# A change to a kernel

A Trainium2 kernel in Tile for eight cores. Each change is traced through the code before it is run; then its result is given, and at the end why.

## The inputs

From the reference program:

~~~python
D_MODEL = 1024
BATCH = 1
SEQ = 1024
DEPTH = 1
D_MIX = D_MODEL
W_A = D_MIX // 2
HA_HEAD_DIM = 128
HA_HEADS = W_A // HA_HEAD_DIM
W_B = D_MIX - W_A
HB_HEAD_DIM = 64
HB_HEADS = W_B // HB_HEAD_DIM
HGRN_CHUNK = 64
DECAY_LORA = max(32, int(round(1.8 * W_B ** 0.5 / 32)) * 32)
AAA_LORA = max(32, int(round(1.8 * W_B ** 0.5 / 32)) * 32)
GATE_LORA = max(32, int(round(0.6 * W_B ** 0.8 / 32)) * 32)
N_HGRN_COLS = 4 * W_A
N_RWKV_COLS = 3 * W_B + DECAY_LORA + AAA_LORA + GATE_LORA
D_IN_PROJ = N_HGRN_COLS + N_RWKV_COLS
D_FF = ((8 * D_MODEL // 3 + 255) // 256) * 256
NORM_EPS = 1e-6
RWKV_GN_EPS = 64e-5
L2_EPS = 1e-12
kernel_name = 'hybrid_hgrn2_rwkv7_macaron'
_first_inputs = setup_float32
~~~

The reference program's inputs, by name, type and shape, before any split over the cores:

~~~text
x: bfloat16 [1, 1024, 1024]
ffn1_norm: bfloat16 [1, 1024]
ffn1_w_gate: bfloat16 [1, 1024, 2816]
ffn1_w_up: bfloat16 [1, 1024, 2816]
ffn1_w_down: bfloat16 [1, 2816, 1024]
mix_norm: bfloat16 [1, 1024]
w_in: bfloat16 [1, 1024, 3744]
hgrn_lb_logits: bfloat16 [2, 512]
hgrn_out_norm: bfloat16 [1, 512]
rwkv_shift_mu: bfloat16 [1, 1696]
rwkv_w0: bfloat16 [1, 512]
rwkv_w2: bfloat16 [1, 32, 512]
rwkv_a0: bfloat16 [1, 512]
rwkv_a2: bfloat16 [1, 32, 512]
rwkv_g2: bfloat16 [1, 96, 512]
rwkv_k_k: bfloat16 [1, 512]
rwkv_k_a: bfloat16 [1, 512]
rwkv_r_k: bfloat16 [1, 8, 64]
rwkv_gn_w: bfloat16 [1, 512]
rwkv_gn_b: bfloat16 [1, 512]
w_out: bfloat16 [1, 1024, 1024]
ffn2_norm: bfloat16 [1, 1024]
ffn2_w_gate: bfloat16 [1, 1024, 2816]
ffn2_w_up: bfloat16 [1, 1024, 2816]
ffn2_w_down: bfloat16 [1, 2816, 1024]
final_norm: bfloat16 [1024]
~~~

## The kernel

This version passes the check below. Parts that the changes do not touch are left out, as marked.

~~~python
from contextlib import ExitStack
import ml_dtypes
import numpy as np
import concourse.bass as bass
import concourse.tile as tile
from concourse import mybir
_N_CORES = 8
C3 = ("core_a", "core_b", "hbm")
BF = mybir.dt.bfloat16
F32 = mybir.dt.float32
AF = mybir.ActivationFunctionType
OP = mybir.AluOpType
G8 = [list(range(8))]
EM05 = 0.6065306597126334
def input_shard_spec() -> dict[str, tuple]:
    return {
        "x": (None, C3, None),
        "ffn1_w_gate": (None, None, C3),
        "ffn1_w_up": (None, None, C3),
        "ffn1_w_down": (None, C3, None),
        "hgrn_lb_logits": (None, ("core_a", "core_b")),
        "rwkv_w0": (None, C3),
        "rwkv_w2": (None, None, C3),
        "rwkv_a0": (None, C3),
        "rwkv_a2": (None, None, C3),
        "rwkv_k_k": (None, C3),
        "rwkv_k_a": (None, C3),
        "rwkv_r_k": (None, C3, None),
        "rwkv_gn_w": (None, C3),
        "rwkv_gn_b": (None, C3),
    }
def _tables():
    i = np.arange(128)
    same = (i[:, None] // 64) == (i[None, :] // 64)
    out = [np.eye(128), np.where(same, 1.0, 0.0)]
    c = np.arange(64)[None, :]
    sl = (i % 64)[:, None]
    for l in range(1, 7):
        b, h = 1 << l, 1 << (l - 1)
        m = (sl // b == c // b) & ((sl // h) % 2 == 0) & ((c // h) % 2 == 1)
        out.append(m.astype(np.float64))
    strict = (c > sl).astype(np.float64)
    incl = (c >= sl).astype(np.float64)
    tail = np.concatenate([strict, incl, strict, incl], axis=1)
    return np.concatenate(out + [tail], axis=1).astype(ml_dtypes.bfloat16)
def kernel(tc: tile.TileContext, ins: dict, outs: list) -> None:
    nc = tc.nc
    V, S, P, T = nc.vector, nc.scalar, nc.gpsimd, nc.tensor
    out = outs[0]
    def bc(ap, axis, n):
        a = ap.unsqueeze(axis)
        sh = list(a.shape)
        sh[axis] = n
        return a.to_broadcast(sh)
    pid_s = nc.sync.partition_id()
    pid_g = nc.gpsimd.partition_id()
    pid_v = nc.vector.partition_id()
    with (
        tc.sbuf_pool(name="W", bufs=1) as W,
        tc.psum_pool(name="PS", bufs=1) as pp,
    ):
        def bank():
            return pp.tile([128, 512], F32, name="b", tag="b", bufs=4)
        def hbank():
            return pp.tile([128, 512], F32, name="h", tag="h", bufs=2)
        def anybank(i):
            return hbank() if i % 3 == 2 else bank()
        tab_np = _tables()
        NT = tab_np.shape[1]
        tab = W.tile([128, NT], BF, name="tab")
        tab_d = nc.inline_tensor(tab_np, name="tabs")
        nc.scalar.dma_start(out=tab[:, 0:128], in_=tab_d[:, 0:128])
        ident = tab[:, 0:128]
        onesbd = tab[:, 128:256]
        mlT = [tab[:, 256 + 64 * k: 320 + 64 * k] for k in range(6)]
        msc = tab[:, 640:896]
        prow = W.tile([12, 128], BF, name="prow")
        nrow = W.tile([28, 128], BF, name="nrow")
        V.memset(prow[:], 0.0)
        w2f = W.tile([128, 128], BF, name="w2f")
        a2f = W.tile([128, 128], BF, name="a2f")
        P.memset(w2f[:], 0.0)
        P.memset(a2f[:], 0.0)
        def nrow_dma(eng, i, nm):
            eng.dma_start(out=nrow[8 * i:min(8 * i + 8, 28), :], in_=ins[nm].rearrange("o (k p) -> (o k) p", p=128))
        nrow_dma(nc.scalar, 0, "ffn1_norm")
        gcol = W.tile([128, 28], F32, name="gcol")
        nh = W.tile([128, 8], F32, name="nh")
        V.memset(nh[:], -0.5)
        x1 = W.tile([128, 1024], F32, name="x1")
        hall = W.tile([128, 8, 1032], BF, name="hall", tag="hall")
        P.memset(hall[:, :, 0:8], 0.0)
        hown = W.tile([128, 8, 136], BF, name="hown")
        wi_q = W.tile([128, 8, 128], BF, name="wi_q", tag="wi_q")
        wi_f = W.tile([128, 8, 128], BF, name="wi_f", tag="wi_f")
        wvi = W.tile([128, 8, 128], BF, name="wvi")
        wvm = W.tile([128, 8, 64], BF, name="wvm")
        muv = W.tile([128, 64], BF, name="muv")
        omv = W.tile([128, 64], F32, name="omv")
        wi_r = W.tile([128, 8, 64], BF, name="wi_r")
        wi_k = W.tile([128, 8, 64], BF, name="wi_k")
        wi_lo = W.tile([128, 8, 64], BF, name="wi_lo")
        wi_gl = W.tile([128, 8, 96], BF, name="wi_gl")
        g2 = W.tile([96, 512], BF, name="g2")
        wg2 = W.tile([128, 8, 2816], BF, name="wg2")
        wu2 = W.tile([128, 3, 2816], BF, name="wu2")
        oall = W.tile([128, 8, 128], BF, name="oall")
        orc = W.tile([128, 8, 128], BF, name="orc")
        ga = W.tile([128, 512], BF, name="ga")
        gb = W.tile([128, 512], BF, name="gb")
        small = W.tile([128, 64], F32, name="small")
        prm = W.tile([128, 24], F32, name="prm")
        rkb = W.tile([128, 1], BF, name="rkb")
        gnw = W.tile([128, 64], BF, name="gnw")
        gnb = W.tile([128, 64], BF, name="gnb")
        def rstd_of(dst, ss, n, scale, eps, scr):
            V.tensor_scalar(out=scr, in0=ss, scalar1=scale, scalar2=eps, op0=OP.mult, op1=OP.add)
            P.tensor_tensor(out=dst, in0=scr, in1=nh[:, 0:n], op=OP.pow)
        epc = W.tile([128, 4], F32, name="epc")
        for i, v in enumerate((1e-6, 64e-5, 1e-30, -0.6931471805599453)):
            V.memset(epc[:, i:i + 1], v)
        EPS = {1e-6: 0, 64e-5: 1}
        def rstd_act(dst, ss, scale, scr, eps=1e-6, after=None):
            with ExitStack() as es:
                if after is not None:
                    es.enter_context(tc.issue_after(after.ins))
                S.activation(out=scr, in_=ss, func=AF.Ln, scale=scale, bias=epc[:, EPS[eps]:EPS[eps] + 1])
                S.activation(out=dst, in_=scr, func=AF.Exp, scale=-0.5)
        wg2r = ins["ffn2_w_gate"].rearrange("o (k p) n -> p (o k) n", p=128)
        wu2r = ins["ffn2_w_up"].rearrange("o (k p) n -> p (o k) n", p=128)
        wd2r = ins["ffn2_w_down"].rearrange("o (k p) n -> p (o k) n", p=128)
        woutr = ins["w_out"].rearrange("o (k p) n -> p (o k) n", p=128)
        def wsl(c0, n, pid=None, step=0):
            a = ins["w_in"].rearrange("o (k p) n -> p (o k) n", p=128)
            if pid is None:
                return a[:, :, c0:c0 + n]
            return a[:, :, bass.ds(c0 + pid * step, n)]
        with tc.sbuf_pool(name="P1", bufs=1) as A:
            wg1 = A.tile([128, 8, 352], BF, name="wg1")
            wu1 = A.tile([128, 8, 352], BF, name="wu1")
            wd1 = A.tile([128, 3, 1024], BF, name="wd1")
            xo = A.tile([128, 1024], BF, name="xo")
            nc.sync.dma_start(out=xo[:], in_=ins["x"][0])
            nc.sync.dma_start(out=wg1[:], in_=ins["ffn1_w_gate"].rearrange("o (k p) n -> p (o k) n", p=128))
            nc.sync.dma_start(out=wu1[:], in_=ins["ffn1_w_up"].rearrange("o (k p) n -> p (o k) n", p=128))
            for i, nm in enumerate(("mix_norm", "ffn2_norm", "hgrn_out_norm")):
                nrow_dma(nc.sync, i + 1, nm)
            wi_ga = A.tile([128, 8, 512], BF, name="wi_ga")
            wdr = ins["ffn1_w_down"]
            def load(dst, src):
                corner = dst[0:1, 0, 0:1] if len(dst.shape) == 3 else dst[0:1, 0:1]
                V.memset(corner, 0.0)
                nc.sync.dma_start(out=dst, in_=src)
            def prefetch(step):
                if step == 0:
                    load(wd1[:, 0:2, :], wdr[0, 0:256, :].rearrange("(k p) n -> p k n", p=128))
                    load(wd1[0:96, 2, :], wdr[0, 256:352, :])
                    load(wi_ga[:], wsl(1536, 512))
                elif step == 1:
                    load(wi_k[:], wsl(2560, 64, pid_s, 64))
                    load(wi_r[:], wsl(2048, 64, pid_s, 64))
                    load(wvi[:, :, 0:64], wsl(3072, 64, pid_s, 64))
                    load(wi_lo[:], wsl(3584, 64))
                    load(wi_f[:], wsl(512, 128, pid_s // 2, 128))
                    load(wi_q[:], wsl(0, 128, pid_s // 2, 128))
                    load(wvi[:, :, 64:128], wsl(1024, 64, pid_s, 64))
                    load(wi_gl[:], wsl(3648, 96))
                    load(g2[:], ins["rwkv_g2"][0])
                elif step < 4:
                    q = step - 2
                    load(wg2[:, 2 * q:2 * q + 2, :], wg2r[:, 2 * q:2 * q + 2, :])
                elif step == 6:
                    for q in (2, 3):
                        load(wg2[:, 2 * q:2 * q + 2, :], wg2r[:, 2 * q:2 * q + 2, :])
                    load(wu2[:, 0:2, :], wu2r[:, 0:2, :])
                    load(wu2[:, 2, :], wu2r[:, 2, :])
            aT = A.tile([128, 3, 1024], BF, name="aT")
            dg = A.tile([128, 128], BF, name="dg")
            def gather(src, gcol0):
                with tc.collective(replica_groups=G8, shared_outs=[hall[:]], sems=2) as cc:
                    for hh in range(2):
                        ps = bank()
                        for k4 in range(4):
                            kd = 4 * hh + k4
                            T.matmul(ps[:, k4 * 128:(k4 + 1) * 128], src[:, kd * 128:(kd + 1) * 128], dg[:], start=True, stop=True)
                        ks = slice(4 * hh, 4 * hh + 4)
                        V.tensor_tensor(out=hown[:, ks, 8:136], in0=ps[:].rearrange("p (k t) -> p k t", k=4), in1=bc(gcol[:, gcol0 + 4 * hh:gcol0 + 4 + 4 * hh], 2, 128), op=OP.mult)
                        inc = cc.remote_dma_broadcast_einops(hall[:, ks, 8:1032], hown[:, ks, 8:136], remote_sem=cc.sems[hh], repeat="R P K F -> S P K (R F)")
                        cc.wait_inc(cc.sems[hh], inc, acquire=[hall[:, ks, :]])
            S.preload_act_table_set("natural_log_exp_and_others")
            jk = A.tile([128, 1024], BF, name="jk", tag="jk", bufs=2)
            S.activation(out=jk[:, 0:512], in_=xo[:, 0:512], func=AF.Square, accum_out=small[:, 0:1])
            V.scalar_tensor_tensor(out=jk[:, 512:1024], in0=xo[:, 512:1024], scalar=1.0, in1=xo[:, 512:1024], op0=OP.mult, op1=OP.mult, accum_out=small[:, 1:2])
            V.tensor_tensor(out=small[:, 2:3], in0=small[:, 0:1], in1=small[:, 1:2], op=OP.add)
            rstd_act(small[:, 4:5], small[:, 2:3], 1.0 / 1024, small[:, 3:4])
            dgi = V.tensor_scalar(out=dg[:], in0=ident, scalar1=small[:, 4:5], scalar2=None, op0=OP.mult)
            ps = bank()
            T.matmul(ps[:, 0:8], nrow[0:8, :], ident[0:8, 0:8], start=True, stop=True)
            with tc.issue_after(dgi.ins):
                V.tensor_copy(gcol[:, 0:8], ps[:, 0:8])
            gather(xo, 0)
            mu = ins["rwkv_shift_mu"]
            pdma = tc.keep_in_program_order(P.dma_start(out=prow[0:3, 0:64], in_=mu[0, 0:1536].rearrange("(c h n) -> c h n", c=3, h=8)[:, bass.ds(pid_g, 1), :].rearrange("c o n -> c (o n)")))
            with tc.issue_after(pdma.ins):
                P.dma_start(out=tab[:, 128:NT], in_=tab_d[:, 128:NT])
                P.dma_start(out=prow[9:11, :], in_=ins["hgrn_lb_logits"][:, :])
                for c, nm in ((3, "rwkv_w0"), (4, "rwkv_a0"), (5, "rwkv_k_k"), (6, "rwkv_k_a")):
# ... lines 208 to 211 left out
                for p in range(2):
                    sl = slice(64 * p, 64 * p + 64)
                    P.dma_start(out=w2f[64 * p:64 * p + 32, sl], in_=ins["rwkv_w2"][0])
                    P.dma_start(out=a2f[64 * p + 32:64 * p + 64, sl], in_=ins["rwkv_a2"][0])
                P.dma_start(out=muv[:], in_=mu[:, bass.ds(pid_g * 64 + 1024, 64)].to_broadcast([128, 64]))
                P.dma_start(out=gnw[:], in_=ins["rwkv_gn_w"][:, :].to_broadcast([128, 64]))
                P.dma_start(out=gnb[:], in_=ins["rwkv_gn_b"][:, :].to_broadcast([128, 64]))
            def gu(ps, w, m, h, kds):
                mm = 128 if m < 2 else 96
                for kd in kds:
                    T.matmul(ps[0:mm, :], w[:, kd, m * 128:m * 128 + mm], hall[:, kd, 8 + h * 512:520 + h * 512], start=(kd == 0), stop=(kd == 7))
            def glu(pg, pu, m, h):
                mm = 128 if m < 2 else 96
                sg = A.tile([128, 512], BF, name="sg", tag="sg", bufs=2)
                si = S.activation(out=sg[0:mm, :], in_=pg[0:mm, :], func=AF.Silu)
                gi = V.tensor_tensor(out=aT[0:mm, m, h * 512:(h + 1) * 512], in0=sg[0:mm, :], in1=pu[0:mm, :], op=OP.mult)
                with tc.issue_after(gi.ins):
                    prefetch(3 * h + m)
# ... lines 230 to 241 left out
            part = A.tile([128, 8, 1024], BF, name="part")
            recv = A.tile([128, 8, 1024], BF, name="recv")
# ... lines 244 to 264 left out
            PIECES = ((0, 512), (512, 256), (768, 256))
            ci = 0
            with tc.collective(replica_groups=G8, shared_outs=[recv[:]], sems=3) as cc:
                for pi, (c0, n) in enumerate(PIECES):
                    per = 512 // n
                    for t2 in range(8 // per):
# ... lines 271 to 280 left out
                        else:
                            V.tensor_copy(dst, src)
                    inc = cc.remote_dma_broadcast_einops(recv[:, :, c0:c0 + n], part[:, :, c0:c0 + n], remote_sem=cc.sems[pi], rearrange="R P S F -> S P R F")
                    cc.wait_inc(cc.sems[pi], inc, acquire=[recv[:, :, c0:c0 + n]])
            x1b = A.tile([128, 1024], BF, name="x1b")
            for pi, (c0, n) in enumerate(PIECES):
                cs = slice(c0, c0 + n)
                ps = bank()
                for r in range(8):
                    T.matmul(ps[:, 0:n], ident, recv[:, r, cs], start=(r == 0), stop=(r == 7))
                V.scalar_tensor_tensor(out=x1[:, cs], in0=ps[:, 0:n], scalar=0.5, in1=xo[:, cs], op0=OP.mult, op1=OP.add)
                jk = A.tile([128, 1024], BF, name="jk", tag="jk", bufs=2)
                S.activation(out=jk[:, 0:n], in_=x1[:, cs], func=AF.Square, accum_out=small[:, 32 + pi:33 + pi])
                V.tensor_copy(x1b[:, cs], x1[:, cs])
            V.tensor_reduce(out=small[:, 36:37], in_=small[:, 32:35], axis=mybir.AxisListType.X, op=OP.add)
            rstd_of(small[:, 38:39], small[:, 36:37], 1, 1.0 / 1024, 1e-6, small[:, 37:38])
            V.tensor_scalar(out=dg[:], in0=ident, scalar1=small[:, 38:39], scalar2=None, op0=OP.mult)
            gather(x1b, 8)
            ps = bank()
            for kd in range(8):
                T.matmul(ps[:], hown[:, kd, 8:136], wi_ga[:, kd, :], start=(kd == 0), stop=(kd == 7))
            tga = A.tile([128, 512], F32, name="tga")
# ... lines 303 to 305 left out
        with tc.sbuf_pool(name="M", bufs=1, reuse_waits="tile") as M:
            etag = {"lox": "e0", "rn": "e0", "lw": "e1", "cP": "e2", "DI": "e2", "eX": "eX2", "oa": "ysb", "osq": "yt"}
            flat = lambda t: t[:].rearrange("p j t -> p (j t)")
            def e32(nm, shape=(8, 64)):
                return M.tile([128] + list(shape), F32, name=nm, tag=etag.get(nm, nm))
            def b1(nm):
                return M.tile([128, 8, 64], BF, name=nm, tag=nm)
            def b2(nm, tag=None, bufs=1):
                return M.tile([128, 8, 128], BF, name=nm, tag=tag or nm, bufs=bufs)
            def behind(*insts):
                st = ExitStack()
                for i in insts:
                    st.enter_context(tc.issue_after(i.ins))
                return st
            def psl(p):
                return slice(64 * p, 64 * p + 64)
            rmask = M.tile([128, 16, 64], BF, name="rmask", tag="rmask")
            P.memset(rmask[:], 1.0)
            P.memset(rmask[:, :, 0:1], 0.0)
            id64 = M.tile([128, 64], F32, name="id64")
            id64b = M.tile([128, 64], BF, name="id64b")
# ... lines 327 to 329 left out
            SC = M.tile([128, 8, 4, 64], BF, name="SC", tag="SC")
            GS = [slice(0, 4), slice(4, 8)]
# ... lines 332 to 365 left out
            def vi_part(ps, g, kds, after, js=range(4)):
                for j4 in js:
                    t0 = 8 + 128 * (4 * g + j4)
                    for kd in kds:
                        with behind(after):
                            T.matmul(ps[:, j4 * 128:(j4 + 1) * 128], hall[:, kd, t0:t0 + 128], wvi[:, kd, :], start=(kd == 0), stop=False, skip_group_check=True)
                            m = T.matmul(ps[:, j4 * 128:j4 * 128 + 64], hall[:, kd, t0 - 1:t0 + 127], wvm[:, kd, :], start=False, stop=(kd == 7), skip_group_check=True)
                return m
            def mix(pss, c, dst):
                om = 15 if c == 8 else 12 + c
                tmp = M.tile([128, 8, 64], F32, name="mixt", tag="mixt", bufs=2)
                for half in range(2):
                    o = pss[half]
                    hs = slice(4 * half, 4 * half + 4)
                    S.activation(out=tmp[:, hs, :], in_=o[:, :, 1:65], func=AF.Copy, scale=prm[:, om:om + 1])
                    V.scalar_tensor_tensor(out=dst[:, hs, :], in0=o[:, :, 0:64], scalar=prm[:, c:c + 1], in1=tmp[:, hs, :], op0=OP.mult, op1=OP.add)
# ... lines 382 to 400 left out
            sq = M.tile([128, 512], BF, name="sq", tag="sq")
# ... lines 402 to 412 left out
            def proj_vi(g, after, ps=None):
                if ps is None:
                    ps = hbank()
                vi_part(ps, g, range(8), after)
                S.copy(vti[:, 4 * g:4 * g + 4, :], ps[:].rearrange("p (j t) -> p j t", j=4))
# ... lines 418 to 433 left out
            AR = M.tile([128, 8, 2, 64], BF, name="AR", tag="AR")
            bh, kh, bp, kp, rk2 = (b1(n) for n in ("bh", "kh", "bp", "kp", "rk2"))
            DI = e32("DI")
# ... lines 437 to 439 left out
            def mmc(stat, mov, js, n=64):
                ps = bank()
                for p in range(2):
                    sl = psl(p)
                    for q, j in enumerate(js):
                        lastmm[0] = T.matmul(ps[sl, q * n:(q + 1) * n], stat(sl, j), mov(sl, j), start=True, stop=True, skip_group_check=True)
                return ps[:, 0:n * len(js)].rearrange("p (j t) -> p j t", t=n)
            GJ = (range(0, 4), range(4, 8))
            J8 = range(8)
            def scores_rb():
                ps = mmc(lambda sl, j: bh[sl, j, :], lambda sl, j: AR[sl, j, 1, :], J8)
                V.tensor_tensor(out=SC[:, :, 1, :], in0=ps, in1=bc(msc4[:, 1], 1, 8), op=OP.mult)
            def scores_k(g):
                ps = mmc(lambda sl, j: kh[sl, j, :], lambda sl, j: AR[sl, j].rearrange("p a t -> p (a t)"), GJ[g], 128)
                V.tensor_tensor(out=SC[:, GS[g], 2:4, :], in0=ps.rearrange("p j (m t) -> p j m t", m=2), in1=bc(msc4[:, 2:4], 1, 4), op=OP.mult)
            def tokmaj(src, dst):
                S.copy(dst, mmc(src, lambda sl, j: id64b[sl, :], J8))
            def sq64(nm, tag=None, bufs=1):
                return M.tile([128, 8, 64], BF, name=nm, tag=tag or nm, bufs=bufs)
# ... lines 459 to 481 left out
            def proj(wt, half):
                ps = hbank()
                for kd in range(8):
                    with behind(ar):
                        T.matmul(ps[:], wt[:, kd, :], hall[:, kd, 8 + 512 * half:8 + 512 * half + 512], start=(kd == 0), stop=(kd == 7))
                return ps[:]
            hg = M.tile([128, 4, 16, 64], F32, name="hg", tag="hg")
            thf, lf, hb, qs = hg[:, 0], hg[:, 1], hg[:, 2], hg[:, 3]
            fl = lambda t: t.rearrange("p n t -> p (n t)")
            HSL = [slice(0, 8), slice(8, 16)]
# ... lines 492 to 495 left out
            RH = M.tile([128, 8, 2, 64], BF, name="RH", tag="kx")
            bpt, kpt = b1("bpt"), b1("kpt")
            cb = M.tile([128, 8], F32, name="cb")
# ... lines 499 to 506 left out
                    anc[l, "V"] = V.tensor_tensor(out=Xp[:, GS[g]], in0=px, in1=bc(id64b[:], 1, 4), op=OP.add)
# ... lines 508 to 526 left out
            for half in range(2):
                ps = proj(wi_q, half)
                tq = M.tile([128, 512], F32, name="tq", tag="mixt", bufs=2)
                with behind(elast):
                    tl = S.activation(out=tq[:], in_=ps, func=AF.Tanh, scale=0.5)
                V.scalar_tensor_tensor(out=fl(qs[:, HSL[half]]), in0=tq[:], scalar=1.0, in1=ps, op0=OP.add, op1=OP.mult)
            P.tensor_copy(hown[:, :, 7:8], hall[:, :, bass.ds(pid_g * 128 + 7, 1)])
            ps = hbank()
            for kd in range(8):
                with behind(ar):
                    T.matmul(ps[0:96, 0:129], wi_gl[:, kd, :], hown[:, kd, 7:136], start=(kd == 0), stop=(kd == 7))
            gl = M.tile([96, 128], F32, name="gl")
            glb = M.tile([96, 128], BF, name="glb")
# ... lines 540 to 559 left out
            UZ = M.tile([128, 8, 2, 64], BF, name="UZ", tag="rx")
# ... lines 561 to 564 left out
            MT, ST = b1("MT"), b1("ST")
            QT = sq64("QT", "asig")
            P.memset(ST[0:64, 0, :], 0.0)
            anc["M", "V"] = V.tensor_tensor(out=MT[:], in0=mmc(lambda sl, j: UZ[sl, j, 1], lambda sl, j: bpt[sl, j], J8), in1=DI[:], op=OP.add)
            pn = pp.tile([128, 2, 512], F32, name="pn", tag="pn", bufs=1)
# ... lines 570 to 594 left out
            with behind(pre2, anc[2, "A"], anc[2, "V"]):
                hex_ = M.tile([128, 3, 16], F32, name="hex")
                qh = M.tile([128, 16, 64], BF, name="qh", tag="qh")
                khh = M.tile([128, 16, 64], BF, name="khh", tag="khh")
                for hs in HSL:
                    S.activation(out=fl(lf[:, hs]), in_=fl(thf[:, hs]), func=AF.Ln, scale=prm[:, 20:21], bias=prm[:, 21:22])
                    S.activation(out=fl(thf[:, hs]), in_=fl(thf[:, hs]), func=AF.Identity, scale=prm[:, 19:20], bias=prm[:, 19:20])
            for h, (va, aa, vb) in enumerate(((anc[2, "V"], anc[4, "A"], anc[5, "V"]), (anc[4, "V"], anc["U", "A"], anc["M", "V"]))):
                hs = HSL[h]
                with behind(va):
                    V.tensor_tensor_scan(out=fl(hb[:, hs]), data0=rmask[:, hs].rearrange("p n t -> p (n t)"), data1=fl(lf[:, hs]), initial=0.0, op0=OP.mult, op1=OP.add)
                    V.tensor_copy(hex_[:, 0, hs], hb[:, hs, 32])
                    P.tensor_tensor(out=hb[:, hs], in0=hb[:, hs], in1=bc(hex_[:, 0, hs], 2, 64), op=OP.subtract)
                    P.tensor_copy(hex_[:, 2, hs], hb[:, hs, 63])
                    P.tensor_tensor(out=hex_[:, 1, hs], in0=hex_[:, 2, hs], in1=hex_[:, 0, hs], op=OP.add)
                with behind(aa, vb):
                    S.activation(out=fl(lf[:, hs]), in_=fl(hb[:, hs]), func=AF.Exp, scale=-1.0)
                    V.tensor_tensor(out=fl(khh[:, hs]), in0=fl(thf[:, hs]), in1=fl(lf[:, hs]), op=OP.mult)
                    S.activation(out=fl(hb[:, hs]), in_=fl(hb[:, hs]), func=AF.Exp)
                    V.scalar_tensor_tensor(out=fl(qh[:, hs]), in0=fl(qs[:, hs]), scalar=0.5, in1=fl(hb[:, hs]), op0=OP.mult, op1=OP.mult)
            with behind(anc["U", "A"]):
                S.activation(out=hex_[:], in_=hex_[:], func=AF.Exp)
            with behind(anc["U", "P"], anc["U", "A"]):
                ktm = b2("ktm")
                for g in range(2):
                    ps = hbank()
                    for j4 in range(4):
                        j = 4 * g + j4
                        T.matmul(ps[:, j4 * 128:(j4 + 1) * 128], khh[:, 2 * j:2 * j + 2, :].rearrange("p n t -> p (n t)"), ident, start=True, stop=True, skip_group_check=True)
                    S.copy(ktm[:, GS[g]], ps[:].rearrange("p (j t) -> p j t", j=4))
                SH = sq64("SH")
                P.memset(SH[:, :, 0:32], 0.0)
                ps = hbank()
                for j in range(8):
                    for p in range(2):
                        n = 2 * j + p
                        for sb in range(2):
                            r0 = 64 * p + 32 * sb
                            T.matmul(ps[r0:r0 + 32, j * 64 + 32 * sb:(j + 1) * 64], khh[:, n, 32 * sb:32 * sb + 32], qh[:, n, 32 * sb:64], start=True, stop=True, skip_group_check=True)
                psv = ps[:].rearrange("p (j t) -> p j t", j=8)
                V.tensor_tensor(out=SH[:, :, 32:64], in0=psv[:, :, 32:64], in1=bc(msc[:, 96:128], 1, 8), op=OP.mult)
                for rs in (slice(0, 32), slice(64, 96)):
                    V.tensor_tensor(out=SH[rs, :, 0:32], in0=psv[rs, :, 0:32], in1=bc(msc[rs, 64:96], 1, 8), op=OP.mult)
            with behind(anc["U", "A"], anc["Q", "V"]):
                us = hg[:, 0].rearrange("p a b -> p (a b)").rearrange("p (v n) -> p v n", n=16)
                dm = hg[:, 1].rearrange("p a b -> p (a b)").rearrange("p (v n) -> p v n", n=16)
                sc_ = hg[:, 3].rearrange("p a b -> p (a b)").rearrange("p (v n) -> p v n", n=16)
                P.tensor_copy(dm, bc(hex_[:, 1, :], 1, 64))
                P.memset(dm[:, :, 0:1], 0.0)
                for p in range(2):
                    sl = psl(p)
                    pu = (hbank, bank)[p]()
                    for j in range(8):
                        T.matmul(pu[:, j * 64:(j + 1) * 64], ktm[sl, j, :], vi[sl, j], start=True, stop=True, skip_group_check=True)
                    V.tensor_tensor(out=us[:, :, p:16:2].rearrange("p v j -> p j v"), in0=pu[:].rearrange("p (j v) -> p j v", j=8), in1=bc(hex_[:, 2, p:16:2], 2, 64), op=OP.mult)
                sp = M.tile([128, 16, 64], BF, name="sp", tag="sp")
                for v in (slice(0, 32), slice(32, 64)):
                    lastscan = V.tensor_tensor_scan(out=fl(sc_[:, v]), data0=fl(dm[:, v]), data1=fl(us[:, v]), initial=0.0, op0=OP.mult, op1=OP.add)
                    anc["S", "V"] = lastscan
                    P.tensor_tensor(out=sp[:, 1:16, v], in0=sc_[:, v, 0:15].rearrange("p v n -> p n v"), in1=bc(hex_[:, 0, 1:16], 2, 32), op=OP.mult)
                P.memset(sp[:, 0, :], 0.0)
            with behind(anc["Y", 1], anc["C", "A"]):
                po = hbank()
                for p in range(2):
                    sl = psl(p)
                    for j in range(8):
                        T.matmul(po[sl, j * 64:(j + 1) * 64], SH[sl, j, :], vi[sl, j], start=(j == 0), stop=False, skip_group_check=True)
                for p in range(2):
                    for j in range(8):
                        T.matmul(po[psl(p), j * 64:(j + 1) * 64], qh[:, 2 * j + p], sp[:, 2 * j + p], start=False, stop=True, skip_group_check=True)
                S.copy(oall[:, :, 0:64], po[:].rearrange("p (j t) -> p j t", j=8))
            ps = hbank()
            with behind(anc["U", "P"], anc["C", "A"]):
                T.matmul(ps[:], glb[:], g2[:], start=True, stop=True)
                S.copy(gb[:], ps[:])
            st = M.tile([128, 6, 8], F32, name="st")
            ysb = e32("ysb")
            ysq = M.tile([128, 2, 4, 64], F32, name="ysq", tag="sq")
            for g in range(2):
                gs = GS[g]
                yv = pys[g][:, 0:256].rearrange("p (j t) -> p j t", j=4)
                S.activation(out=ysq[:, g], in_=yv, func=AF.Square)
                with behind(anc["S", "V"]):
                    V.tensor_reduce(out=st[:, 0, gs], in_=yv, axis=mybir.AxisListType.X, op=OP.add)
                    V.scalar_tensor_tensor(out=st[:, 1, gs], in0=st[:, 0, gs], scalar=-1.0 / 64, in1=st[:, 0, gs], op0=OP.mult, op1=OP.mult)
                    V.tensor_reduce(out=st[:, 2, gs], in_=ysq[:, g], axis=mybir.AxisListType.X, op=OP.add)
                    V.tensor_tensor(out=st[:, 2, gs], in0=st[:, 2, gs], in1=st[:, 1, gs], op=OP.add)
                    rstd_act(st[:, 4, gs], st[:, 2, gs], 1.0 / 64, st[:, 3, gs], eps=64e-5, after=pre2)
                    V.scalar_tensor_tensor(out=ysb[:, gs], in0=bc(st[:, 0, gs], 2, 64), scalar=-1.0 / 64, in1=yv, op0=OP.mult, op1=OP.add)
                    V.tensor_tensor(out=ysb[:, gs], in0=ysb[:, gs], in1=bc(gnw[:], 1, 4), op=OP.mult)
                    V.tensor_tensor(out=ysb[:, gs], in0=ysb[:, gs], in1=bc(st[:, 4, gs], 2, 64), op=OP.mult)
                    anc["O", "V"] = V.tensor_tensor(out=oall[:, gs, 64:128], in0=ysb[:, gs], in1=bon[:, gs], op=OP.add)
            with tc.collective(replica_groups=G8, shared_outs=[orc[:]], sems=2) as cc:
                for a in range(2):
                    cs = slice(64 * a, 64 * a + 64)
                    inc = cc.remote_dma_broadcast_einops(orc[:, :, cs], oall[:, :, cs], remote_sem=cc.sems[a], rearrange="R P S F -> S P R F")
                    cc.wait_inc(cc.sems[a], inc, acquire=[orc[:, :, cs]])
            CH = 1024
            early = [(W, "wi_f", 1), (W, "wi_q", 1), (M, "eN", 1), (M, "k2", 1), (M, "mixt", 2), (M, "mixt", 2), (M, "eX2", 1), (M, "e0", 1), (M, "e1", 1)]
            wu = [[wu2[:, k, q * CH:min((q + 1) * CH, 2816)] for q in range(3)] for k in range(3)]
            hl = W.tile([128, 8256], BF, name="hl", tag="hall")
            for k in range(2):
                nc.sync.dma_start(out=hl[:, 2816 * k:2816 * k + 2816], in_=wu2r[:, 3 + k, :])
                wu.append([hl[:, 2816 * k + q * CH:2816 * k + min((q + 1) * CH, 2816)] for q in range(3)])
            for k in range(5, 8):
                row = []
                for q in range(3):
                    pl, tg, nb = early.pop(0)
                    n = min(CH, 2816 - q * CH)
                    t = pl.tile([128, CH], BF, name=f"wu{k}_{q}", tag=tg, bufs=nb)
                    nc.sync.dma_start(out=t[:, 0:n], in_=wu2r[:, k, q * CH:q * CH + n])
                    row.append(t[:, 0:n])
                wu.append(row)
            wo = []
            for k, (tg, nb) in enumerate([("eP", 1), ("eC", 1), ("kkr", 1), ("bt", 1), ("Xp", 2), ("Xp", 2), ("TT", 2), ("TT", 2)]):
                t = M.tile([128, CH], BF, name=f"wo{k}", tag=tg, bufs=nb)
                nc.sync.dma_start(out=t[:], in_=woutr[:, k, :])
                wo.append(t)
            oT = hl[:, 5632:6656].rearrange("p (k t) -> p k t", k=8)
            x2b = hl[:, 6656:7680]
            wd = []
            with behind(anc["O", "V"]):
                for k, (tg, nb) in enumerate([("RR", 2), ("RR", 2), ("kx", 1), ("rx", 1), ("asig", 1), ("e2", 1), ("AR", 1), ("rmask", 1), ("khh", 1), ("qh", 1), ("ktm", 1), ("SH", 1), ("sp", 1)]):
                    t = M.tile([128, CH], BF, name=f"wd{k}", tag=tg, bufs=nb)
                    load(t[:], wd2r[:, k, :])
                    wd.append(t)
                hgl = M.tile([128, 8192], BF, name="hgl", tag="hg")
                fng, oc = hgl[:, 6144:7168], hgl[:, 7168:8192]
                scl = M.tile([128, 4096], BF, name="scl", tag="SC")
                h3 = scl[:, 3072:4096].rearrange("p (k t) -> p k t", k=8)
                for k in range(13, 22):
                    t = hgl[:, CH * (k - 13):CH * (k - 12)] if k < 19 else scl[:, CH * (k - 19):CH * (k - 18)]
                    load(t, wd2r[:, k, :])
                    wd.append(t)
                load(fng, ins["final_norm"][:].unsqueeze(0).to_broadcast([128, 1024]))
            s2 = M.tile([128, 4, 8], F32, name="s2")
            oa, osq = e32("oa"), e32("osq")
            V.tensor_copy(oa[:], orc[:, :, 0:64])
            S.activation(out=flat(osq), in_=flat(oa), func=AF.Square)
            V.tensor_reduce(out=s2[:, 0, 0:4], in_=osq[:].rearrange("p (h b) v -> p h (b v)", b=2), axis=mybir.AxisListType.X, op=OP.add)
            rstd_act(s2[:, 2, 0:4], s2[:, 0, 0:4], 1.0 / 128, s2[:, 1, 0:4], after=pre2)
            for h in range(4):
                V.scalar_tensor_tensor(out=oc[:, 128 * h:128 * h + 128], in0=oa[:, 2 * h:2 * h + 2, :].rearrange("p b v -> p (b v)"), scalar=s2[:, 2, h:h + 1], in1=ga[:, 128 * h:128 * h + 128], op0=OP.mult, op1=OP.mult)
            V.tensor_tensor(out=oc[:, 512:1024].rearrange("p (r v) -> p r v", r=8), in0=orc[:, :, 64:128], in1=gb[:].rearrange("p (r v) -> p r v", r=8), op=OP.mult)
            for hh in range(2):
                ps = bank()
                for k4 in range(4):
                    kd = 4 * hh + k4
                    T.matmul(ps[:, k4 * 128:(k4 + 1) * 128], oc[:, kd * 128:(kd + 1) * 128], ident, start=True, stop=True)
                if hh == 0:
                    V.tensor_tensor(out=oT[:, 0:4, :], in0=ps[:].rearrange("p (k t) -> p k t", k=4), in1=bc(gcol[:, 24:28], 2, 128), op=OP.mult)
                else:
                    S.copy(oT[:, 4:8, :], ps[:].rearrange("p (k t) -> p k t", k=4))
            pw = [bank(), bank()]
            for kds in (range(4), range(4, 8)):
                for dh in range(2):
                    for kd in kds:
                        T.matmul(pw[dh][:], oT[:, kd, :], wo[kd][:, 512 * dh:512 * dh + 512], start=(kd == 0), stop=(kd == 7))
            for dh in range(2):
                ds = slice(512 * dh, 512 * dh + 512)
                V.tensor_tensor(out=x2b[:, ds], in0=pw[dh][:], in1=x1[:, ds], op=OP.add)
                V.tensor_tensor(out=x1[:, ds], in0=pw[dh][:], in1=x1[:, ds], op=OP.add)
                jb = hbank()
                S.activation(out=jb[:], in_=x1[:, ds], func=AF.Square, accum_out=small[:, 40 + dh:41 + dh])
            V.tensor_tensor(out=small[:, 42:43], in0=small[:, 40:41], in1=small[:, 41:42], op=OP.add)
            rstd_act(small[:, 44:45], small[:, 42:43], 1.0 / 1024, small[:, 43:44], after=pre2)
            rs2 = small[:, 44:45]
            for hh in range(2):
                ps = bank()
                for k4 in range(4):
                    kd = 4 * hh + k4
                    T.matmul(ps[:, k4 * 128:(k4 + 1) * 128], x2b[:, kd * 128:(kd + 1) * 128], ident, start=True, stop=True)
                V.tensor_tensor(out=h3[:, 4 * hh:4 * hh + 4, :], in0=ps[:].rearrange("p (k t) -> p k t", k=4), in1=bc(gcol[:, 16 + 4 * hh:20 + 4 * hh], 2, 128), op=OP.mult)
            K1 = ("lob", "lot", "bh", "kh", "bp", "kp", "rk2", "bpt", "kpt", "vti", "MT", "ST")
            a2T = []
            for c in range(6):
                n = 512 if c < 5 else 256
                pg, pu = bank(), bank()
                c0 = 512 * (c % 2)
                for kd in range(8):
                    T.matmul(pg[:, 0:n], h3[:, kd, :], wg2[:, kd, c * 512:c * 512 + n], start=(kd == 0), stop=(kd == 7))
                for kd in range(8):
                    T.matmul(pu[:, 0:n], h3[:, kd, :], wu[kd][c // 2][:, c0:c0 + n], start=(kd == 0), stop=(kd == 7))
                sg = M.tile([128, 512], F32, name="sg2", tag=("ysb", "yt")[c % 2])
                S.activation(out=sg[:, 0:n], in_=pg[:, 0:n], func=AF.Silu, scale=rs2)
                act = M.tile([128, 512], BF, name="act", tag=K1[2 * c])
                V.scalar_tensor_tensor(out=act[:, 0:n], in0=pu[:, 0:n], scalar=rs2, in1=sg[:, 0:n], op0=OP.mult, op1=OP.mult)
                ps = hbank()
                for q in range(n // 128):
                    T.matmul(ps[:, q * 128:(q + 1) * 128], act[:, q * 128:(q + 1) * 128], ident, start=True, stop=True)
                at = M.tile([128, 4, 128], BF, name="at", tag=K1[2 * c + 1])
                S.copy(at[:, 0:n // 128, :].rearrange("p k t -> p (k t)"), ps[:, 0:n])
                a2T += [at[:, q, :] for q in range(n // 128)]
            for dh in range(2):
                ds = slice(512 * dh, 512 * dh + 512)
                ps = bank()
                for k in range(22):
                    T.matmul(ps[:], a2T[k], wd[k][:, ds], start=(k == 0), stop=(k == 21))
                V.scalar_tensor_tensor(out=x1[:, ds], in0=ps[:], scalar=0.5, in1=x1[:, ds], op0=OP.mult, op1=OP.add)
                jb = hbank()
                S.activation(out=jb[:], in_=x1[:, ds], func=AF.Square, accum_out=small[:, 48 + dh:49 + dh])
            V.tensor_tensor(out=small[:, 50:51], in0=small[:, 48:49], in1=small[:, 49:50], op=OP.add)
            rstd_of(small[:, 52:53], small[:, 50:51], 1, 1.0 / 1024, 1e-6, small[:, 51:52])
            og = W.tile([128, 8, 1024], BF, name="og", tag="hall")
            outr = out.rearrange("b (r p) n -> p (b r) n", p=128)
            with tc.collective(replica_groups=G8, shared_outs=[og[:]], sems=2) as cc:
                for dh in range(2):
                    ds = slice(512 * dh, 512 * dh + 512)
                    V.scalar_tensor_tensor(out=oc[:, ds], in0=x1[:, ds], scalar=small[:, 52:53], in1=fng[:, ds], op0=OP.mult, op1=OP.mult)
                    inc = cc.remote_dma_broadcast_einops(og[:, :, ds], oc[:, ds], remote_sem=cc.sems[dh], repeat="R P F -> S P R F")
                    cc.wait_inc(cc.sems[dh], inc, acquire=[og[:, :, ds]])
            for dh in range(2):
                ds = slice(512 * dh, 512 * dh + 512)
                nc.sync.dma_start(out=outr[:, :, ds], in_=og[:, :, ds])
~~~

## The check

Each version is built for the chip and then run in the instruction-level simulator with its race detector on. The run must end, and the outputs must be finite and agree with the reference within bounds. A version can fail by a data race, a semaphore race, a deadlock, NaN or inf, wrong values, a read of memory that it has not written, or a refusal by the build. The simulator fills memory that was never written with NaN and refuses most reads of bytes that still belong to an earlier tile. Tile gives a tile its slot at its first write; tiles of one tag take their slots in the order in which the code first writes them, while other ready work may be reordered; a deadlock over slots is found when the kernel is built. The race detector takes semaphore waits and drains, with what follows from them, as order. Queue order serves between TensorE's matmuls and transposes, except in the row-tile case below; on another engine it does not order a compute instruction's write after an earlier compute instruction's read, whatever the distance. It also counts as data races, when nothing orders them, two engines on one PSUM bank and 32-partition quadrant, reads included; two matmuls from different row tiles of one tiling mode into one bank and quadrant; and two Pool instructions in which different Q7 cores both read or both write the same 16 partitions, the cores being counted from each operand's start partition. A wait on an engine's compute instruction covers its earlier compute instructions. Most reads of SBUF or PSUM bytes last written under another tensor's name are refused, padding included.

## Change 1, to the kernel above

~~~diff
--- before.py
+++ after.py
@@ -4,6 +4,7 @@
 import concourse.bass as bass
 import concourse.tile as tile
 from concourse import mybir
+from concourse.replica_groups import PhysicalAddress, get_dma_mask_from_physical, logical_to_physical_core_id
 _N_CORES = 8
 C3 = ("core_a", "core_b", "hbm")
 BF = mybir.dt.bfloat16
@@ -797,12 +798,22 @@
             rstd_of(small[:, 52:53], small[:, 50:51], 1, 1.0 / 1024, 1e-6, small[:, 51:52])
             og = W.tile([128, 8, 1024], BF, name="og", tag="hall")
             outr = out.rearrange("b (r p) n -> p (b r) n", p=128)
-            with tc.collective(replica_groups=G8, shared_outs=[og[:]], sems=2) as cc:
-                for dh in range(2):
-                    ds = slice(512 * dh, 512 * dh + 512)
-                    V.scalar_tensor_tensor(out=oc[:, ds], in0=x1[:, ds], scalar=small[:, 52:53], in1=fng[:, ds], op0=OP.mult, op1=OP.mult)
-                    inc = cc.remote_dma_broadcast_einops(og[:, :, ds], oc[:, ds], remote_sem=cc.sems[dh], repeat="R P F -> S P R F")
-                    cc.wait_inc(cc.sems[dh], inc, acquire=[og[:, :, ds]])
             for dh in range(2):
                 ds = slice(512 * dh, 512 * dh + 512)
-                nc.sync.dma_start(out=outr[:, :, ds], in_=og[:, :, ds])
+                V.scalar_tensor_tensor(out=oc[:, ds], in0=x1[:, ds], scalar=small[:, 52:53], in1=fng[:, ds], op0=OP.mult, op1=OP.mult)
+            with tc.collective(replica_groups=G8, shared_outs=[og[:]], sems=2) as cc:
+                for arm in tc.SwitchCoreId([mybir.EngineType.Pool, mybir.EngineType.SP], n=512):
+                    rank = arm.logical % 8
+                    base = arm.logical - rank
+                    phys = [logical_to_physical_core_id(base + q, arm.node_id_4) for q in range(8)]
+                    masks = [get_dma_mask_from_physical(p, phys[0]) for p in phys]
+                    root = PhysicalAddress.from_phys(phys[0], node_id=arm.node_id_4)
+                    for dh in range(2):
+                        ds = slice(512 * dh, 512 * dh + 512)
+                        cc.remote_dma(og[:, rank, ds], oc[:, ds], remote_sem=cc.sems[dh], pid=root.pnc, routing_id=root.rid, dma_engine_mask=masks[rank])
+                    if rank == 0:
+                        for dh in range(2):
+                            cc.wait_inc(cc.sems[dh], sum(m.bit_count() for m in masks), acquire=[og[:, :, 512 * dh:512 * dh + 512]])
+                        for dh in range(2):
+                            ds = slice(512 * dh, 512 * dh + 512)
+                            nc.sync.dma_start(out=outr[:, :, ds], in_=og[:, :, ds])
~~~

### Trace

1. The diff, in order.
   - Import: `PhysicalAddress`, `get_dma_mask_from_physical` and `logical_to_physical_core_id` are added; no memory is touched.
   - The two final `V.scalar_tensor_tensor` calls move ahead of the collective. They write `oc[:, 0:512]` and `oc[:, 512:1024]`.
   - The collective keeps `shared_outs=[og[:]]` and two semaphores, but its body becomes `tc.SwitchCoreId([Pool, SP], n=512)`.
   - The broadcast becomes `cc.remote_dma(og[:, rank, ds], oc[:, ds], ...)`, addressed to one root, `phys[0]`.
   - `cc.wait_inc` and the two stores into `outr[:, :, ds]` move under `if rank == 0`.

2. The moved arithmetic.
   - For dh=0 it reads `x1[:, 0:512]`, `small[:, 52:53]` and `fng[:, 0:512]`; for dh=1 it reads the other halves.
   - `rstd_of` writes `small[:, 52:53]` just above, `x1` comes from the final FFN loop, and `fng` from `load(fng, ...)`. All writers precede these reads in the code, under the same tile names.
   - `oc` is `hgl[:, 7168:8192]`. Its earlier contents were read by the transposes for `oT`, which are followed by the projection, the FFN and the norm on the way to `x1`.
   - Does the move overwrite data still in use? No: the values of `x1` used here depend on those transposes, and Tile tracks the WAR on `oc`.

3. Addresses and shapes in the arms.
   - With logical ID 0: rank=0, base=0, and `phys` lists the places of logical IDs 0 to 7. The destination is `og[:, 0, 0:512]`, then `og[:, 0, 512:1024]`.
   - With logical ID 3: rank=3, base=0, destination `og[:, 3, ds]`. With ID 7: `og[:, 7, ds]`.
   - Each source and destination is 128 partitions by 512 bf16, so 1024 bytes per partition and 128 KiB per transfer.
   - Eight ranks by two halves fill `[128, 8, 1024]` once, without overlap.
   - Is the rank order that of the old broadcast? Index R there is the source rank, and `outr` uses `(r p)`, so row 128*r+p comes from rank r. The layout agrees if the group order is the logical order, which `G8 = [list(range(8))]` gives.

4. Semaphore counts at the root.
   - For half 0, each sender r raises `cc.sems[0]` at the root through `masks[r]`. The wait asks for the sum of the eight `bit_count()` values.
   - The Trainium skill's DMA page says that participating engines finish independently and that only the full count shows that all data has landed.
   - Can dh=1 fill the count of dh=0? No: it has `cc.sems[1]`, and each semaphore receives one transfer from each of eight senders.
   - With eight engines per mask, purely as an illustration, the wait would be for 64, met only by all eight senders. Whether each mask's bit count equals its increments rests on the builder; nothing printed contradicts it.

5. Reuse of the `hall` slot.
   - `og` takes the tag of `hl`, which holds `wu[3]`, `wu[4]`, `oT` and `x2b`. Could a remote core write the root's slot while the root still reads `hl`?
   - `og` remains in `shared_outs` on every core, so the collective still owns the readiness exchange. Tile orders `og` behind the accessors of `hl` within the core.
   - The old all-gather had the same peers and the same destination tile, and the new senders are a subset of its destinations. The printed code shows no write outside the declared tile.

6. Ordering of the stores at the root.
   - Both waits are issued, each with `acquire` on its own half of `og`; then SP issues the store of `og[:, :, 0:512]` and the store of `og[:, :, 512:1024]`.
   - Each store reads bytes covered by its acquire: eight rows of 512 columns. Pool and SP are both in the switch, and no other engine has an instruction in an arm.
   - DMA from SBUF to DRAM is legal on SP, and neither transfer casts, as both ends are bf16-sized copies through the path used earlier. No PSUM operand appears.
   - No ordering fault shows here.

7. The ranks that are not the root.
   - Rank 1: two `cc.remote_dma` calls run, both aimed at rank 0. `rank == 0` is false, so neither waits nor stores run. Ranks 2 to 7 do the same.
   - Does anything else write `out` on those cores? The name occurs in `out = outs[0]` and `outr = out.rearrange(...)`; the only stores into `outr` are the two in the guarded arm. The left-out lines all lie before the M section's last stage, and nothing printed there refers to `out`.
   - Is `out` one DRAM tensor common to all cores? In the version before, every core stored all 8 by 1024 columns of every partition to its `outr` with nothing ordering one core's store against another's. A shared tensor would have had eight unordered writers, so that version points to an `out` per core.
   - Before the change each core therefore received every row and wrote a full result. Afterwards seven of eight hold an `out` that no instruction has written.
   - The simulator fills never-written memory with NaN. If the check compares every core's output, ranks 1 to 7 show NaN. If it takes the output from core 0 alone, the root's store is complete by steps 3, 4 and 6. The printed text says only that the outputs must be finite and agree with the reference within bounds.

8. Could the idle cores hang or race? They wait for nothing on `cc.sems`, and no increment is aimed at those semaphores on them. The root waits on increments that every rank issues unconditionally, so no cycle appears. A core that ends early leaves its `og` unread.

9. Weighing. The exchange itself traces clean in rows, counts and acquires. The one substantial loss is the output on seven cores: the all-gather and the replicated store are both gone there. Under a check of all cores' outputs that fault is met on every schedule, as NaN in unwritten outputs. Under a check of core 0 only, the version passes, its riskiest access being the root's read of `og`, closed by the two full-count waits. The wording about outputs favours the first reading, with real doubt left. The forecast is NaN.

Verdict before the run: it produces NaN or inf (chance of passing: 44 in 100).

### Result

The version passed the check.

## Why change 1 passed

A near version read memory that it had not written, or went out of bounds:

~~~text
concourse.bass_interp.WorkerFailure: Worker process crashed during simulation: 2 (exit code 1), 3 (exit code 1), 5 (exit code 1), 6 (exit code 1), 7 (exit code 1)
Worker 2 raised RuntimeError: Attempt to read data for sbuf tensor og_2293 (id: 190) accessed memory that's potentially conflicting with
- hl_1902 (line 696, id: 136)
(The other workers' errors are in this exception's `raised`, and on stderr.)
~~~

From that version to this one:

~~~diff
--- before.py
+++ after.py
@@ -803,5 +803,5 @@
                 V.scalar_tensor_tensor(out=oc[:, ds], in0=x1[:, ds], scalar=small[:, 52:53], in1=fng[:, ds], op0=OP.mult, op1=OP.mult)
             with tc.collective(replica_groups=G8, shared_outs=[og[:]], sems=2) as cc:
-                for arm in tc.SwitchCoreId([mybir.EngineType.Pool], n=512):
+                for arm in tc.SwitchCoreId([mybir.EngineType.Pool, mybir.EngineType.SP], n=512):
                     rank = arm.logical % 8
                     base = arm.logical - rank
@@ -815,5 +815,5 @@
                         for dh in range(2):
                             cc.wait_inc(cc.sems[dh], sum(m.bit_count() for m in masks), acquire=[og[:, :, 512 * dh:512 * dh + 512]])
-            for dh in range(2):
-                ds = slice(512 * dh, 512 * dh + 512)
-                nc.sync.dma_start(out=outr[:, :, ds], in_=og[:, :, ds])
+                        for dh in range(2):
+                            ds = slice(512 * dh, 512 * dh + 512)
+                            nc.sync.dma_start(out=outr[:, :, ds], in_=og[:, :, ds])
~~~

The place most likely to break is the read of `og` on cores whose `og` nobody fills. Every sender pushes to one root, `phys[0]`, so on the other seven cores the `hall` slot still holds bytes last written as `hl`.

What keeps it right is that both stores, `nc.sync.dma_start(out=outr[:, :, ds], in_=og[:, :, ds])`, sit inside the arm under `if rank == 0`, with SP among the engines of the switch. Only the root reads `og`. There `acquire=[og[:, :, 512 * dh:512 * dh + 512]]` makes each store wait for the full count of its half. `cc.wait_inc` by itself holds no engine; the store, as a dependent in the same arm, takes that arm's count. All eight rows of a half are then written under the name `og`.

The near version had the stores after the join, on every core. A dependent after the join waits for the largest count over the arms, and the join pads the other arms up to it, so on the other cores the stores went ahead although no row had landed there. Its message lists workers 2, 3, 5, 6 and 7 as crashed, none of them the root, and prints the error of worker 2 alone: a read of `og_2293` on bytes in conflict with `hl_1902`. That is the check's rule against reading bytes last written under another tensor's name.

The pass also shows that the check did not fail the run for `out` being stored by the root alone; how it picks outputs is not printed.

On a chip. No chip run of this version is shown, and a pass in the simulator leaves that open.

The trace in hindsight. Step 9 went wrong. Step 7 had left two readings open, one of them "If the check compares every core's output, ranks 1 to 7 show NaN." Step 9 chose that one; that the check reads every core's `out` was assumed. Step 7's argument that `out` is per core, drawn from eight unordered writers, is an inference that the run does not settle either way. No printed line says how outputs are collected. The explicit `if rank == 0` around both stores was evidence for a root-only result; step 9 saw this reading and ranked it second.

Step 8's "The root waits on increments" and step 6's "Both waits are issued" are loose: the wait falls on the two stores through `acquire`, not on `cc.wait_inc`. Step 8's "They wait for nothing on `cc.sems`" is not exact either: the join pads the other arms up to the root's count, and the end of the kernel waits for every announced count, which the padding meets, so its finding of no hang stands.

Steps 3, 4 and 6 hold: eight rows, one semaphore per half, one full count per store. Step 5 covered remote writes into the reused slot but did not ask what an unguarded read of `og` on a non-root core would meet. The printed `tag="hall"` shared by `hl` and `og` showed it: `hl`'s bytes. Step 8 noted only that such an `og` goes unread.

To carry over. When an all-gather becomes a gather to one root, check that each remaining read of the landing tile runs only on the root and waits for the full count, since on the other cores the slot keeps its former tenant's bytes. Do not forecast NaN from unwritten outputs on other cores unless the text says those outputs are compared.
